# A change to a kernel

A Trainium2 kernel in Tile. Each change is traced through the code before it is run; then its result is given, and at the end why.

## The inputs

From the reference program:

~~~python
D_MODEL = 1024
BATCH = 1
SEQ = 1024
DEPTH = 2
MEM_LEN = 256
N_MIXERS = 3
HEAD_DIM = 64
N_MIX_HEADS = 12
MIX_WIDTH = N_MIX_HEADS * HEAD_DIM
N_MEM_HEADS = 4
MEM_WIDTH = N_MEM_HEADS * HEAD_DIM
OUT_WIDTH = MIX_WIDTH + MEM_WIDTH
Q_BLOCK = 128
MLA_Q_RANK = 256
MLA_KV_RANK = 128
MLA_NOPE_DIM = 64
MLA_ROPE_DIM = 32
MLA_QK_DIM = MLA_NOPE_DIM + MLA_ROPE_DIM
MLA_V_DIM = 64
ROPE_THETA = 10000.0
MOBA_BLOCK = 256
MOBA_TOPK = 3
D_FF = 2816
CONV_WIDTH = 3
EPS = 1e-6
POS_OFFSET_MAX = 1024
FOX_IN = 3 * MIX_WIDTH + N_MIX_HEADS + MEM_WIDTH
MLA_IN = MLA_Q_RANK + MLA_KV_RANK + MLA_ROPE_DIM + MEM_WIDTH
MOBA_IN = 3 * MIX_WIDTH + MEM_WIDTH
kernel_name = 'hybrid_fox_mla_moba_memxattn_convffn'
~~~

The reference program's inputs, by name, type and shape:

~~~text
x: float32 [1, 1024, 1024]
mem: float32 [1, 256, 1024]
positions: int32 [1, 1024]
norm_mix: float32 [2, 1024]
norm_ffn: float32 [2, 1024]
w_out: float32 [2, 1024, 1024]
mem_norm: float32 [1024]
w_mem_kv: float32 [1024, 512]
mem_q_gain: float32 [2, 64]
mem_k_gain: float32 [2, 64]
fox_w_in: float32 [1, 1024, 2572]
fox_b_f: float32 [1, 12]
fox_q_gain: float32 [1, 64]
fox_k_gain: float32 [1, 64]
mla_w_in: float32 [1, 1024, 672]
mla_qa_norm: float32 [1, 256]
mla_kva_norm: float32 [1, 128]
mla_w_q_up: float32 [1, 256, 1152]
mla_w_kv_up: float32 [1, 128, 1536]
mla_q_gain: float32 [1, 96]
mla_k_gain: float32 [1, 96]
moba_w_in: float32 [0, 1024, 2560]
moba_q_gain: float32 [0, 64]
moba_k_gain: float32 [0, 64]
ffn_w_up: float32 [2, 1024, 5632]
ffn_conv_w: float32 [2, 3, 5632]
ffn_conv_b: float32 [2, 5632]
ffn_w_down: float32 [2, 2816, 1024]
~~~

## The kernel

This version passes the check below. Parts that the changes do not touch are left out, as marked.

~~~python
from contextlib import ExitStack
import concourse.bass as bass
import concourse.tile as tile
from concourse import mybir
from concourse._compat import with_exitstack
F32 = mybir.dt.float32
F32R = mybir.dt.float32r
BF16 = mybir.dt.bfloat16
I32 = mybir.dt.int32
AF = mybir.ActivationFunctionType
OP = mybir.AluOpType
AX = mybir.AxisListType.X
PSUM = bass.MemoryType.PSUM
DRAM = bass.MemoryType.DRAM
P = 128
D = 1024
S = 1024
NT = S // P
ND = D // P
# ... lines 20 to 28 left out
NCH = DFF // P
# ... lines 30 to 62 left out
def hybrid_kernel(ctx: ExitStack, tc: tile.TileContext, A, out):
# ... lines 64 to 105 left out
    def open_pool(name, bufs, **kw):
        return tc.alloc_tile_pool(name=name, bufs=bufs, reuse_waits="tile", **kw)
    const = open_pool("const", 1)
    small = open_pool("small", 2)
# ... lines 110 to 135 left out
    b_f = const.tile([P, NH], F32, name="b_f")
    g_cols = const.tile([P, 16], F32, name="g_cols")
    def masks():
        nc.vector.tensor_copy(idb, ident)
        nc.gpsimd.memset(mS, 0.0)
        nc.gpsimd.affine_select(mS, mS, pattern=[[1, P]], compare_op=OP.is_ge, fill=NEG,
                                base=0, channel_multiplier=-1)
        nc.gpsimd.memset(mQ, 0.0)
        nc.gpsimd.affine_select(mQ, mQ, pattern=[[-1, 256]], compare_op=OP.is_ge, fill=NEG,
                                base=0, channel_multiplier=1)
        nc.gpsimd.memset(mQ[:, 128:256], NEG)
        nc.vector.tensor_copy(sel4, ones1[0:4, 0:1].to_broadcast([4, P]))
        nc.gpsimd.affine_select(sel4[:, 0:64], sel4[:, 0:64], pattern=[[0, 64]], compare_op=OP.is_ge, fill=0.0,
                                base=1, channel_multiplier=-1)
        nc.gpsimd.affine_select(sel4[:, 64:128], sel4[:, 64:128], pattern=[[0, 64]], compare_op=OP.is_ge, fill=0.0,
                                base=-2, channel_multiplier=1)
        nc.vector.tensor_copy(VHm[:, :, :, 64], ones1[:, 0:8].rearrange("p (a b) -> p a b", a=2))
    GAINS = [("fox_q", A["fox_q_gain"][0], HD, HD ** -0.5), ("fox_k", A["fox_k_gain"][0], HD, None),
             ("mem_q0", A["mem_q_gain"][0], HD, HD ** -0.5), ("mem_k0", A["mem_k_gain"][0], HD, None),
             ("mem_q1", A["mem_q_gain"][1], HD, HD ** -0.5), ("mem_k1", A["mem_k_gain"][1], HD, None),
             ("mla_q", A["mla_q_gain"][0], QK, QK ** -0.5), ("mla_k", A["mla_k_gain"][0], QK, None),
             ("qa0", A["mla_qa_norm"][0, 0:128], P, None), ("qa1", A["mla_qa_norm"][0, 128:256], P, None),
             ("kva", A["mla_kva_norm"][0], P, None)]
    GC = {g[0]: i for i, g in enumerate(GAINS)}
    def gains():
        rows = small.tile([16, P], F32, name="g_rows", bufs=1)
        nc.vector.memset(rows, 0.0)
        for i, (key, src, n, scale) in enumerate(GAINS):
            late(nc.sync.dma_start(rows[i:i + 1, 0:n], bass.AP(tensor=src.tensor, offset=src.offset, ap=[[0, 1], [1, n]])))
        px = psX()
        transpose(px[:, 0:16], rows, ident[:16, :16])
        nc.vector.tensor_copy(g_cols, px[:, 0:16])
        for i, (key, src, n, scale) in enumerate(GAINS):
            if scale is not None:
                nc.vector.tensor_scalar(g_cols[:, i:i + 1], g_cols[:, i:i + 1], scale, None, op0=OP.mult)
    def gc(key, n):
        i = GC[key]
        return g_cols[0:n, i:i + 1]
    def rsqrt(ss, n, width):
        v = small.tile([P, 32], F32, name="rs_v")[:, :width]
        y = small.tile([P, 32], F32, name="rs_y", bufs=6)[:, :width]
        t = small.tile([P, 32], F32, name="rs_t")[:, :width]
        nc.vector.tensor_scalar(v, ss, 1.0 / n, EPS, op0=OP.mult, op1=OP.add)
        nc.vector.tensor_scalar(y.bitcast(I32), v.bitcast(I32), -0.5, 1597463007.0, op0=OP.mult, op1=OP.add)
        for i in range(3):
            nc.vector.tensor_tensor(t, y, y, op=OP.mult)
            nc.vector.scalar_tensor_tensor(t, t, -0.5, v, op0=OP.mult, op1=OP.mult)
            nc.vector.scalar_tensor_tensor(y, t, 1.5, y, op0=OP.add, op1=OP.mult)
        return y
    def sumsq(acc, src, n):
        junk = small.tile([P, 1024], BF16, name="junk", bufs=1)
        nc.scalar.activation(junk[:, :n], src, AF.Square, accum_out=acc)
    class Norm:
        def __init__(self, src, gain):
            self.src, self.gain, self.r, self.h = src, gain, {}, {}
        def stats(self, *ts):
            ss = small.tile([P, 4], F32, name="n_ss", bufs=3)
            for i, t in enumerate(ts):
                sumsq(ss[:, i:i + 1], self.src(t), D)
            y = rsqrt(ss[:, :len(ts)], D, len(ts))
            for i, t in enumerate(ts):
                self.r[t] = y[:, i:i + 1]
        def scale(self, t, h):
            nc.vector.scalar_tensor_tensor(h, self.src(t), self.r[t], self.gain, op0=OP.mult, op1=OP.mult)
            self.h[t] = h
        def apply(self, t, hi, lo):
            ps = psS().rearrange("p (c i) -> p c i", c=ND)
            for c in range(ND):
                transpose(ps[:, c, :], self.h[t][:, c * P:(c + 1) * P], ident)
            copy("a", hi, ps)
            sub("v", lo, ps, hi.bitcast(F32))
    AHEAD = {0: (2, 3), 2: (4, 5), 4: (6, 7)}
    class Pools:
        pass
    pl = Pools()
    pl.turn = 0
    def slot(name="slot", dt=F32):
        return pl.slots.tile([P, 1024], dt, name=name, tag="slot")
    LATER = (8, 20, 22)
    EARLY = 6
# ... lines 216 to 225 stand in the diff
    SPAN = {"final2": 0.68, "final2m": 0.75, "max2m": (0.0, 0.75), "max2": (0.0, 0.68), "prep2": (0.25, 1.0), "prep1": (0.0, 0.2), "max1": (0.25, 0.7), "max1m": (0.25, 0.8), "final1": 0.8}
    def attention(heads, leads, offset=0, bg=None, fill={}):
        def maxpass(h):
            mA = small.tile([P, 12], F32, name="mA")
            def chunk(segs, n, col):
                px = psX()
                width = segs[0][2]
                for qt, k0, nk, off, mc, mw in segs:
                    mm(px[:, off:off + nk], h.max_q(qt), h.max_k(k0, nk), True, True)
                    if mw:
                        mm(px[:, off + mc:off + mc + mw], idb, mQ[:, :mw], False, True)
                nc.vector.tensor_reduce(mA[:, col:col + n],
                                        px[:, :n * width].rearrange("p (a b) -> p a b", a=n), axis=AX, op=OP.max)
            def final():
                if len(h.max_chunks) > 4:
                    nc.vector.tensor_tensor(mA[:, 4:8], mA[:, 4:8], mA[:, 8:12], op=OP.max)
                px = psX()
                transpose(px[:8, :P], mA[:, 0:8], ident)
                row = small.tile([8, P], F32R, name="mrow")
                nc.vector.tensor_scalar(row, px[:8, :P], -1.0, None, op0=OP.mult)
                nc.sync.dma_start(h.QA[h.mrow:h.mrow + 1, :].bitcast(F32), row.bitcast(F32))
            return [lambda c=c: chunk(*c) for c in h.max_chunks] + [final]
        def score_units(h, g):
            half, parts = h.groups[g]
            state = {}
            def part(i):
                if i == 0:
                    state["ps"] = psS()
                ps = state["ps"]
                kt, q0, n, off = parts[i]
                passes = h.passes(kt, q0, n)
                for j, (l, r) in enumerate(passes):
                    mm(ps[:, off:off + n], l, r, j == 0, j == len(passes) - 1)
                if h.causal and q0 == kt * P:
                    mm(ps[:, off:off + P], idb, mS, False, True)
                if i == len(parts) - 1:
                    pend.append((h, g, *probs(ps, off + n)))
            return [lambda i=i: part(i) for i in range(len(parts))]
        def probs(ps, w):
            pf = pl.pf.tile([P, 1024], F32, name="pf")[:, :w]
            ph = pl.p.tile([P, 1024], F32R, name="ph")[:, :w]
            plo = pl.p.tile([P, 1024], F32R, name="plo", bufs=pl.nplo)[:, :w]
            pl.turn += 1
            if pl.turn % pl.dve_turn:
                nc.scalar.activation(ph, ps[:, :w], AF.Exp)
                nc.scalar.activation(pf, ps[:, :w], AF.Exp)
            else:
                nc.scalar.activation(pf, ps[:, :w], AF.Exp)
                copy("v", ph, pf)
            sub("p", plo, pf, ph.bitcast(F32))
            return ph, plo
        def av_units(h, g, ph, plo):
            half, parts = h.groups[g]
            def hi(i):
                if i == 0 and (g == 0 or h.groups[g - 1][0] != half):
                    h.o[half] = psO()
                kt, q0, n, off = parts[i]
                c0 = q0 - half * 512
                vh, vl = h.v(kt)
                o = h.o[half]
                mm(o[:65, c0:c0 + n], vh, ph[:, off:off + n], i == 0 and (g == 0 or h.groups[g - 1][0] != half))
                mm(o[:64, c0:c0 + n], vl, ph[:, off:off + n], False)
            def lo(i):
                kt, q0, n, off = parts[i]
                c0 = q0 - half * 512
                vh, vl = h.v(kt)
                mm(h.o[half][:65, c0:c0 + n], vh, plo[:, off:off + n], False, True)
                if i == len(parts) - 1 and (g == len(h.groups) - 1 or h.groups[g + 1][0] != half):
                    evacuate(h, half)
            r = range(len(parts))
            return [lambda i=i: hi(i) for i in r], [lambda: [lo(i) for i in r]]
        def evacuate(h, half):
            if half == 0:
                h.oh = slot("oh")
                if h.row % 2 == 0:
                    pl.OT[h.row // 2] = h.oh
                    pl.sum[h.row // 2] = small.tile([16, P], F32, name="sums")
            copy("a" if h.causal else pl.ev, h.oh[:65, half * 512:half * 512 + 512], h.o[half][:65])
            if half == 1:
                r, b = divmod(h.row, 2)
# ... lines 306 to 320 left out
        def norm2(r, half):
            raw = pl.OT[r]
# ... lines 323 to 325 left out
            mul("v", raw[:, hs], raw[:, hs], px)
# ... lines 327 to 331 left out
        with tc.high_priority(offset=offset):
# ... lines 333 to 345 left out
        for i, h in enumerate(heads):
            pl.mark.append(tc.cur_priority)
            side = []
            def add(pieces, a, b):
                side.extend((a + (b - a) * j / len(pieces), f) for j, f in enumerate(pieces))
            if i + 1 < n:
                if leads[i + 1] == 2:
                    *chunks, final = rest if i else maxpass(heads[1])
                    add(chunks, *SPAN["max2" if h.causal else "max2m"])
                    side.append((SPAN["final2" if h.causal else "final2m"], final))
                else:
# ... lines 357 to 359 left out
                    side.append((SPAN["final1"], final))
# ... lines 361 to 363 left out
            if bg and i in bg:
                side.extend(bg[i])
            side.sort(key=lambda a: a[0])
            total = sum(2 * len(parts) + 1 for half, parts in h.groups)
            done = 0
            def step(unit):
# ... lines 370 to 372 left out
                while side and side[0][0] * total < done:
                    side.pop(0)[1]()
# ... lines 375 to 383 left out
            for f in side:
# ... lines 385 to 530 left out
    def out_proj(L, load_x, after, rest, raws, new_w):
        for half in range(2):
            hs = slice(half * 512, half * 512 + 512)
            W = {}
            with tc.high_priority(offset=0 if half else tc.cur_priority - pl.mark[-EARLY_W]):
                for i, r in enumerate(pl.order):
                    raw = raws.tile([P, 512], F32, name="wo_raw")
                    nc.sync.dma_start(raw, A["w_out"][L, r * P:(r + 1) * P, hs])
                    w = new_w(half, i).tile([P, 2, 512], F32R, name="wo_w")
                    split(w[:, 0], w[:, 1], raw, "a", "p" if i % 2 else "v")
# ... lines 541 to 573 left out
    class FFN:
# ... lines 575 to 579 left out
        def __init__(self, L, side):
            self.L, self.side, self.other = L, side, "left" if side == "right" else "right"
            self.rp, self.fc = open_pool("f_raw", 3, side=side), open_pool("f_const", 1, side=side)
            self.cw = self.fc.tile([P, 4, 2 * NCH], F32, name="cw")
# ... lines 584 to 586 left out
            self.x47, self.t1, self.t2, self.x03, self.hx = (open_pool(n, 1, side=side)
# ... lines 588 to 604 left out
        def load_up(self, c, j):
            raw = self.rp.tile([P, ND, P], F32, name="f_raw")
            col = j * DFF + c * P
            nc.sync.dma_start(raw, A["ffn_w_up"][self.L][:, col:col + P].rearrange("(c p) j -> p c j", p=P))
            self.raws[c, j] = raw
# ... lines 610 to 612 left out
        def make_sums(self, c, *names):
            b = self.blocks(c)
            s = self.sums.setdefault(c, {})
            for n in names:
                s[n] = self.sp.tile([P, 4, P], F32, name=f"f_{n}")
# ... lines 618 to 629 left out
            op = self.op.tile([P, 2, 4, P], F32R, name="f_op")
            split(op[:, 0], op[:, 1], src, "a", le)
            self.ops[c, k] = op
        def taps(self):
            L = self.L
            raw = self.cr.tile([P, S], F32, name="f_cv")[0:2 * NCH, 0:512].rearrange("p (a b) -> p a b", a=4)
            nc.scalar.dma_start(raw[:, 0:3, :], A["ffn_conv_w"][L].rearrange("k (c j) -> c k j", j=P))
            nc.scalar.dma_start(raw[:, 3, :], A["ffn_conv_b"][L].rearrange("(c j) -> c j", j=P))
            px = psB()
            for k in range(4):
                transpose(px[:, k * 44:(k + 1) * 44], raw[:, k, :], ident[:44, :44])
            copy("v", self.cw, px[:, :176].rearrange("p (a b) -> p a b", a=4))
        def block(self, name):
# ... lines 643 to 645 left out
            pool = open_pool("f_" + name, 1, side=self.other)
            self.pools.append(pool)
# ... lines 648 to 668 left out
            self.begun.add(acc)
            for d in range(4):
                for i, (x, y) in enumerate(((0, 0), (0, 1), (1, 0))):
                    mm(o, op[:, x, d], B[:, y, d], fresh and d == 0 and i == 0, d == 3 and i == 2)
        def behind(self, c, k):
            acc = self.acc
            tail, head = slice(512, 1024), slice(0, 512)
            def add(o, x, y):
                nc.vector.tensor_tensor(o, x, y, op=OP.add)
            if k == 1:
                self.p1 = self.pu.tile([P, 512], F32, name="f_p1")
                copy("a", self.p1, acc["a"])
            elif k == 6:
                self.u2 = self.pu.tile([P, 512], F32, name="f_u2", bufs=1)
                add(self.u2, acc["b"], self.p1)
            elif k == 2:
                self.cg = self.cr.tile([P, S], F32, name="f_cg")
                copy("a", self.cg[:, head], acc["a"])
            elif k == 7:
                self.u3 = self.pu.tile([P, 512], F32, name="f_u3", bufs=1)
                add(self.u3, acc["b"], self.p1)
                self.cv = self.cr.tile([P, S], F32, name="f_cv")
            elif k == 3:
                add(self.cg[:, tail], acc["c"], self.u2)
            self.done.add(k)
            for need, o, x in (({7, 5}, tail, "c"), ({7, 4}, head, "d")):
                if k in need and self.done >= need:
                    add(self.cv[:, o], acc[x], self.u3)
            if k in (4, 5, 7) and self.done >= {4, 5, 7}:
                self.val = self.conv(c, 1, self.cv)
            if k == 3:
                gate = self.conv(c, 0, self.cg)
                mul("v", self.val, gate, self.val)
                self.g[c] = self.val
                self.acc, self.begun, self.done = {}, set(), set()
        def conv(self, c, j, src):
            ch, cw = j * NCH + c, self.cw
            v = self.cvp.tile([P, S], F32, name="f_v")
            nc.scalar.activation(v, src, AF.Identity, bias=cw[:, 3, ch:ch + 1], scale=cw[:, 2, ch:ch + 1])
            for k in (1, 2):
                nc.vector.scalar_tensor_tensor(v[:, k:], src[:, :S - k], cw[:, 2 - k, ch:ch + 1], v[:, k:],
                                               op0=OP.mult, op1=OP.add)
            if j == 0:
                nc.scalar.activation(v, v, AF.Silu)
            return v
        def store(self, c):
            nc.sync.dma_start(g_d[c * P:(c + 1) * P, :], self.g.pop(c))
        def look(self, n):
            if n >= len(self.seq):
                return
            c, k = self.seq[n]
            i = n - 7 * c
            if i == (0 if c else 2):
                self.make_sums(c, "S1", "S2")
            self.make_op(c, k)
            if i == 2:
                self.make_sums(c, "S3", "S4")
            if i == (3 if c else 4) and c + 1 < NCH:
                self.load_up(c + 1, 0)
            if i == 5 and c + 2 < NCH:
                self.load_up(c + 2, 1)
        def run(self, finish):
            self.hx.release()
            self.op, self.sp, self.pu, self.cr = (open_pool(n, b, side=self.other) for n, b in
                                                  (("f_op", 6), ("f_S", 1), ("f_pu", 2), ("f_cr", 1)))
            self.B, self.g, self.pools = {}, {}, []
            self.acc, self.begun, self.done = {}, set(), set()
            self.seq = [(c, k) for c in range(NCH) for k in (self.ORDER if c else self.FIRST)]
            self.plan_down()
            pin[0] = True
            self.look(0)
            self.block("B11")
            self.taps()
            self.look(1)
            self.block("B21")
            self.look(2)
            def negated_T4():
                for u in range(4):
                    sub("pv"[u % 2], self.T2[:, u], X[u][:, 512:1024], self.T2[:, u])
                self.x03.release()
            def last_block():
                self.block("B22")
                self.x47.release()
                self.cvp = open_pool("f_v", 3, side=self.side)
            first = [(lambda: self.block("T2"), lambda: self.look(3)),
                     (negated_T4, lambda: self.block("T3"), lambda: self.look(4)),
                     (lambda: self.block("T4"), self.t2.release, lambda: self.look(5), lambda: self.look(6)),
                     (lambda: self.block("T1"), self.t1.release, lambda: self.look(7)),
                     (last_block, lambda: self.look(8)),
                     (lambda: self.look(9), lambda: self.look(10)),
                     (lambda: self.look(11),)]
            for n, (c, k) in enumerate(self.seq):
                self.product(c, k)
# ... lines 762 to 776 stand in the diff
            self.slots = [[pool.tile([P, S], F32, name=f"f_d{i}") for i in range(n)]
                          for pool, n in ((self.raw2, 10), (self.raw3, 8))]
            if self.side == "left":
# ... lines 780 to 794 stand in the diff
                    self.load_down(0, n, 1)
                load_x(range(4, NT))
            for n, (s, k, i) in enumerate(self.dseq):
                if (s, k, i) == (len(self.blocks_of) - 1, 3, 0):
                    self.p_tail = tc.cur_priority
                self.down(s, k, i, finish)
                self.dlook(n + 2)
            pin[0] = False
            for p in (xp, self.op2, self.raw3, self.dsum, self.raw2, self.op, self.fc, self.rp):
                p.release()
        DOWN = {1: ("A11", "B11", 0, True, (0, 0)), 5: ("S1", "T1", 1, True, (1, 1)), 6: ("S2", "T2", 0, False, (0, 1)),
                3: ("S4", "B22", 1, False, (0, 1)), 7: ("S3", "T3", 0, False, (1, 1)), 2: ("A12", "B21", 1, True, (0, 0)),
                4: ("A22", "T4", 0, False, (1, 0))}
        BLOCKS = (4, 4, 3)
        def plan_down(self):
            self.blocks_of, c = [], 0
            for n in self.BLOCKS:
                self.blocks_of.append([c + 2 * i for i in range(n)])
                c += 2 * n
            self.dseq = [(s, k, i) for s, cs in enumerate(self.blocks_of) for k in self.DOWN for i in range(len(cs))]
            self.dops, self.dT, self.D = {}, {}, {}
        def load_down(self, s, i, odd):
            if s >= len(self.blocks_of) or i >= len(self.blocks_of[s]):
# ... lines 818 to 825 stand in the diff
                dma = nc.sync.dma_start(raw, src[c * P:(c + 1) * P, :])
                self.D[s, i, odd, j] = raw
            return dma
        def operand(self, s, i, name, j):
            h0, h1 = slice(0, 512), slice(512, 1024)
            e, o = (self.D.get((s, i, odd, j)) for odd in range(2))
            if name in ("A11", "B11"):
                return e[:, h0]
            if name in ("A21", "B12", "S3", "T3"):
                return e[:, h1]
            if name in ("A12", "B21"):
                return o[:, h0]
            if name in ("A22", "B22"):
                return o[:, h1]
            return self.dT[s, i, j]
        def down_sums(self, s, k, i):
            g, w = ({n: self.operand(s, i, n, j) for n in names} if k != 1 else None
                    for j, names in enumerate((("A11", "A12", "A21", "A22"), ("B11", "B12", "B21", "B22"))))
            if k == 5:
                for j in range(2):
                    self.dT[s, i, j] = self.dsum.tile([P, 512], F32, name=f"f_D{j}")
            S_, T_ = (self.dT.get((s, i, j)) for j in range(2))
            if k == 5:
                nc.vector.tensor_tensor(S_, g["A21"], g["A22"], op=OP.add)
                sub("v", T_, w["B12"], w["B11"])
            elif k == 6:
                sub("v", S_, S_, g["A11"])
                sub("v", T_, w["B22"], T_)
            elif k == 3:
                sub("v", S_, g["A12"], S_)
            elif k == 7:
                sub("v", g["A21"], g["A11"], g["A21"])
                sub("v", w["B12"], w["B22"], w["B12"])
            elif k == 2:
                sub("v", T_, w["B21"], T_)
        def dsplit(self, n):
            s, k, i = self.dseq[n]
            out = []
            for j in range(2):
                src = self.operand(s, i, self.DOWN[k][j], j)
                hl = (self.op if n < 6 or n % 5 < 3 else self.op2).tile([P, 2, 4, P], F32R, name="f_op").rearrange(
                    "p a b c -> p a (b c)")
                split(hl[:, 0], hl[:, 1], src, "a", "v" if j and n % VD == 0 else "p")
                out.append(hl)
            self.dops[n] = out
            if k == 7:
                self.load_down(s + 1, i, 0)
# ... lines 873 to 884 stand in the diff
            N = len(self.blocks_of[s])
            aname, bname, st, start, (th, dh) = self.DOWN[k]
            if k == 1 and i == 0:
                two = [psS(), psS()]
                sets = [[t[:, a * 512:a * 512 + 512] for t in two for a in range(2)], [psB() for a in range(4)]]
                self.sets = sets[::-1] if s % 2 else sets
            last = s == len(self.blocks_of) - 1
            outer = last and k == 4
            if outer and i < N - 1:
                return
            hs = slice(dh * 512, dh * 512 + 512)
            ops = [self.dops.pop(m) for m in (range(n - N + 1, n + 1) if outer else (n,))]
            for u in range(4):
                ps = self.sets[st][u]
                for m, (G, W) in enumerate(ops):
                    for y, (a, b) in enumerate(((0, 0), (0, 1), (1, 0))):
                        mm(ps, G[:, a, u * P:(u + 1) * P], W[:, b], start and i == 0 and y == 0,
                           i == N - 1 and m == len(ops) - 1 and y == 2)
                if i == N - 1 and u % 2:
                    for v in (u - 1, u):
                        t = th * 4 + v
                        nc.vector.tensor_tensor(X[t][:, hs], X[t][:, hs], self.sets[st][v], op=OP.add)
                        if last and k in (2, 4):
                            finish(t)
    pl.slots = slots = open_pool("slots", 18)
    l0 = open_pool("l0", 1)
    mq0 = [l0.tile([P, NT, P], F32, name=f"mq{i}") for i in range(2)]
    cum = l0.tile([16, 2, S], F32R, name="cum")
    pl.OT, pl.sum, pl.rows = {}, {}, {}
    hp, wr, wp = open_pool("h0", 1), open_pool("w0r", 3), open_pool("w0", 10)
    Th, Tl = zip(*((hp.tile([P, ND, P], F32R, name=f"hTh{t}"), hp.tile([P, ND, P], F32R, name=f"hTl{t}"))
                   for t in range(NT)))
    fwin = A["fox_w_in"][0]
    def load_w(c, after=lambda d: None):
        W = []
        n = 256 if c == 6 else 396 if c == 0 else 384
        for d in range(ND):
            after(d)
            rows = fwin[d * P:(d + 1) * P, :]
            if c == 0:
                if d % 2 == 0:
                    two = slot("w0_raw").rearrange("p (c j) -> p c j", c=2)
                    rows = fwin[d * P:(d + 2) * P, :].rearrange("(c p) j -> p c j", p=P)
                    for i in range(2):
                        nc.sync.dma_start(two[:, i, :384].rearrange("p (a j) -> p a j", a=3),
                                          rows[:, i, :3 * MIX].rearrange("p (a j) -> p a j", a=3)[:, :, 0:P])
                    nc.sync.dma_start(two[:, :, 384:396], rows[:, :, 3 * MIX:3 * MIX + NH])
                raw = two[:, d % 2]
            else:
                raw = wr.tile([P, 384], F32, name="w_raw")
                if c == 6:
                    late(nc.sync.dma_start(raw[:, :n], rows[:, 3 * MIX + NH:FOX_IN]))
                else:
                    late(nc.sync.dma_start(raw.rearrange("p (a j) -> p a j", a=3),
                                           rows[:, :3 * MIX].rearrange("p (a j) -> p a j", a=3)[:, :, c * P:(c + 1) * P]))
            w = wp.tile([P, 2, 396], F32R, name="w_w")
            split(w[:, 0, :n], w[:, 1, :n], raw[:, :n], "a", "v" if d % 2 else "p")
            W.append((w[:, 0, :n], w[:, 1, :n]))
        return W
    def project(W, t):
        n = W[0][0].shape[1]
        pb = psB()
        mm3(pb[:, :n], [u for d in range(ND) for u in ((Th[t][:, d], W[d][0]), (Th[t][:, d], W[d][1]),
                                                       (Tl[t][:, d], W[d][0]))])
        return pb
    xt = [slot("xt") for t in range(NT)]
    gain0 = slot("gain0")
    norm0 = Norm(lambda t: xt[t], gain0)
    def load_x(t):
        late(nc.sync.dma_start(xt[t], x_d[t * P:(t + 1) * P, :]))
    load_x(0)
    row_bcast(gain0, A["norm_mix"][0], D)
    norm0.stats(0)
    fz = small.tile([P, NT, NH], F32, name="fz", bufs=1)
    QKV = []
    def pair(c, W, extra=()):
        extra = list(extra)
        q, k, v = slot("q"), slot("k"), slot("v")
        ss = small.tile([P, NT, 4], F32, name="ss")
        for t in range(NT):
# ... lines 965 to 989 left out
    class Memory:
# ... lines 991 to 1002 left out
        def apply(self, t):
            if t == 0:
                self.mT = [[slot("mT", F32R).rearrange("p (c i) -> p c i", c=ND) for t in range(2)] for i in range(2)]
            self.norm.apply(t, self.mT[0][t], self.mT[1][t])
        def products(self, c):
            if c == 0:
                self.ps = psS()
            if c % 2 == 0:
                self.raw = slot("wm_raw")
                nc.sync.dma_start(self.raw.rearrange("p (c j) -> p c j", c=2),
                                  A["w_mem_kv"][c * P:(c + 2) * P, :].rearrange("(c p) j -> p c j", p=P))
            w = slot("wm", F32R)
            split(w[:, 0:512], w[:, 512:1024], self.raw[:, (c % 2) * 512:(c % 2) * 512 + 512], "a", "v")
            for t in range(2):
                for i, (l, r) in enumerate(((self.mT[0][t][:, c], w[:, 0:512]), (self.mT[0][t][:, c], w[:, 512:1024]),
                                            (self.mT[1][t][:, c], w[:, 0:512]))):
                    mm(self.ps[:, t * 512:(t + 1) * 512], l, r, c == 0 and i == 0, c == ND - 1 and i == 2)
# ... lines 1020 to 1033 left out
        def pieces(self):
            return ([lambda t=t: self.apply(t) for t in range(2)] + [lambda c=c: self.products(c) for c in range(ND)] +
# ... lines 1036 to 1062 left out
    def mem_q_norm(ssm, tiles, t0=0, n=NT, eng="pp"):
# ... lines 1064 to 1085 left out
    for t in range(NT):
        if t == 2:
            p_last = tc.cur_priority
# ... lines 1089 to 1096 left out
    qkp, vp = open_pool("qk0", 1), open_pool("v0", 3)
    pl.pf, pl.p, pl.nplo = open_pool("pf0", 2), open_pool("p0", 3), 3
# ... lines 1099 to 1114 left out
    rest = attention(fox + mem, [2] * 16, offset=tc.cur_priority - p_last)
    for p in (pl.p, pl.pf, vp, qkp, l0):
        p.release()
    ffn = FFN(0, "right")
# ... lines 1119 to 1122 left out
    raws, wp = open_pool("wo_r", 2), open_pool("wo", 12)
# ... lines 1124 to 1128 left out
    def spill(t):
        nc.sync.dma_start(x1_d[t * P:(t + 1) * P, :], X[t])
        p_fin.append(tc.cur_priority)
    ffn.run(spill)
    l1 = open_pool("l1", 1)
# ... lines 1134 to 1136 left out
    qkA, hp, xtp, w1 = open_pool("qkA", 1), open_pool("h1", 2), open_pool("xt1", 4), open_pool("w1", 8)
# ... lines 1138 to 1140 left out
    def early(p):
        return tc.high_priority(offset=max(tc.cur_priority - p, 0))
# ... lines 1143 to 1145 left out
    for t in range(2):
        Th[t], Tl[t] = hp.tile([P, ND, P], F32R, name="h1Th"), hp.tile([P, ND, P], F32R, name="h1Tl")
    w1r = open_pool("w1_r", 3, side="right")
    with early(ffn.p_tail):
# ... lines 1150 to 1153 left out
        for d in range(ND):
            raw = w1r.tile([P, N1 + N2], F32, name="w1_raw")
            nc.sync.dma_start(raw, mwin[d * P:(d + 1) * P, :])
            w = w1.tile([P, 2, N1 + N2], F32R, name="w1_w")
            split(w[:, 0], w[:, 1], raw, "a", "v" if d % 2 else "p")
            W.append(w)
    w1r.release()
    pl.slots = slots = open_pool("slots1", 9, side="right")
    pl.OT, pl.sum, pl.rows = {}, {}, {}
    lt = open_pool("lt", 1, side="right")
    LTh = lt.tile([P, 3, S], F32R, name="LTh")
    LTl = lt.tile([P, 3, S], F32R, name="LTl")
    tmp, gw = open_pool("tmp", 2, side="right"), open_pool("gw", 1, side="right")
    gpools, vpools = [open_pool("gA", 1, side="right")], [open_pool("vA", 1, side="right")]
# ... lines 1168 to 1201 left out
    class Group:
# ... lines 1203 to 1205 left out
        def begin(self):
            g = self.g
            raw = tmp.tile([P, 768], F32, name="g_raw", tag="t")[:, :640]
            nc.sync.dma_start(raw[:, 0:384].rearrange("p (c j) -> p c j", c=2),
                              wq[:, g * 192:(g + 1) * 192].rearrange("(c p) j -> p c j", p=P))
            nc.sync.dma_start(raw[:, 384:640], wkv[:, g * 256:(g + 1) * 256])
            self.w = gw.tile([P, 2, 640], F32R, name="g_w")
            split(self.w[:, 0], self.w[:, 1], raw, "a", "p")
# ... lines 1214 to 1283 left out
    def project1(t, a, n):
        pb = psB()
        mm3(pb[:, :n], [u for d in range(ND) for u in ((Th[t][:, d], W[d][:, 0, a:a + n]),
# ... lines 1287 to 1347 left out
    def swap():
# ... lines 1349 to 1353 left out
        pl.pf, pl.p, pl.nplo = open_pool("pf1", 2), open_pool("p1", 3), 3
        pl.pools = [open_pool("gB", 1), open_pool("vB", 2), open_pool("qkB", 1)]
        gpools.append(pl.pools[0])
        vpools.append(pl.pools[1])
        qk_set(pl.pools[2], 1)
# ... lines 1359 to 1363 left out
    at = {r: i for i, r in enumerate(ORDER)}
# ... lines 1365 to 1389 left out
    def turn_over():
        for p in (vpools[0], gpools[0], gw, tmp, lt):
            p.release()
        late_pools.extend((open_pool("ot1", 4, side="right"), open_pool("wo1_r", 2, side="right"),
                           open_pool("wo1", 4, side="right")))
# ... lines 1395 to 1408 left out
    for p in pl.pools[::-1] + [pl.p, pl.pf, qkA, l1]:
# ... lines 1410 to 1414 left out
    wB = open_pool("wo2", 8)
# ... lines 1416 to 1443 left out
~~~

## The check

Each version is built for the chip and then run in the instruction-level simulator with its race detector on. The run must end, and the outputs must be finite and agree with the reference within bounds. A version can fail by a data race, a semaphore race, a deadlock, NaN or inf, wrong values, a read of memory that it has not written, or a refusal by the build. The simulator fills memory that was never written with NaN and refuses most reads of bytes that still belong to an earlier tile. Tile gives a tile its slot at its first write; tiles of one tag take their slots in the order in which the code first writes them, while other ready work may be reordered; a deadlock over slots is found when the kernel is built.

## Change 1, to the kernel above

~~~diff
--- before.py
+++ after.py
@@ -216,10 +216,8 @@
     GEND = 0.1
     VE = "vp"
     VD = 3
-    PEND = 5
     TURN2 = (6, 2)
     G1 = 1.5
-    XO = range(NT - 1, -1, -1)
     EARLY_W = 1
     EV = ("v", "a")
     TURN = (3, 4)
@@ -762,15 +760,19 @@
                 self.behind(c, k)
                 for f in first[n] if n < 7 else (lambda: self.look(n + self.LOOK),):
                     f()
-                if n == len(self.seq) - PEND:
-                    p_end = tc.cur_priority
                 if c and n - 7 * c == 2:
                     self.store(c - 1)
-                if n == len(self.seq) - 5:
+                if n == len(self.seq) - 6:
                     self.load_down(0, 0, 0)
+                    self.rp2 = open_pool("f_r4", 1, side=self.side)
+                    self.load_down(0, 1, 0)
+                if n == len(self.seq) - 4:
+                    p_end = tc.cur_priority
                     self.dlook(0)
+                if n == len(self.seq) - 3:
+                    self.dlook(1)
             self.store(NCH - 1)
-            for p in self.pools[::-1] + [self.cr, self.pu, self.sp, self.cvp]:
+            for p in self.pools[::-1] + [self.cr, self.pu, self.sp, self.rp2, self.cvp]:
                 p.release()
             self.raw2, self.dsum, self.raw3, self.op2 = (open_pool(n, b, side=self.other) for n, b in
                                                          (("f_even", 1), ("f_DS", 4), ("f_odd", 1), ("f_op2", 4)))
@@ -780,15 +782,14 @@
                 self.slots = [s[::-1] for s in self.slots]
             self.turn = list(TURN2)
             xp = open_pool("f_x", 1, side=self.side)
-            for t in XO:
+            for t in range(NT) if self.side == "right" else range(NT - 1, -1, -1):
                 X[t] = xp.tile([P, D], F32, name=f"f_x{t}")
             def load_x(ts):
                 for t in ts:
                     nc.sync.dma_start(X[t], xr_d[t * P:(t + 1) * P, :])
             with tc.high_priority(offset=tc.cur_priority - p_end):
-                for n in range(1, len(self.blocks_of[0])):
+                for n in range(2, len(self.blocks_of[0])):
                     dma = self.load_down(0, n, 0)
-                self.dlook(1)
             with tc.high_priority(offset=tc.cur_priority - p_end), tc.issue_after(dma.ins):
                 load_x(range(4))
                 for n in range(len(self.blocks_of[0])):
@@ -818,8 +819,9 @@
                 return
             c = self.blocks_of[s][i] + odd
             for j, src in enumerate((g_d, A["ffn_w_down"][self.L])):
-                if c == 0:
-                    raw = self.rp.tile([P, ND, P], F32, name="f_raw").rearrange("p a b -> p (a b)")
+                if c == 0 or c == 2:
+                    pool = self.rp2 if c and j else self.rp
+                    raw = pool.tile([P, ND, P], F32, name="f_raw").rearrange("p a b -> p (a b)")
                 else:
                     raw = self.slots[odd][self.turn[odd] % len(self.slots[odd])]
                     self.turn[odd] += 1
@@ -873,12 +875,9 @@
             if k == 4:
                 self.load_down(s + 1, i, 1)
         def dlook(self, n):
-            if n == 0:
-                self.dsplit(0)
-                return
             if n < len(self.dseq):
                 self.dsplit(n)
-            if n + 2 < len(self.dseq):
+            if 4 <= n + 2 < len(self.dseq):
                 self.down_sums(*self.dseq[n + 2])
         def down(self, s, k, i, finish):
             n = self.dseq.index((s, k, i))
~~~

### Trace

1. The diff in order.
- `PEND` and `XO` go.
- `run`: `load_down(0, 0, 0)` moves from `len - 5` to `len - 6`. A one-slot pool `f_r4` (`self.rp2`) opens there, and `load_down(0, 1, 0)` follows. `p_end` and `dlook(0)` are at `len - 4`, `dlook(1)` at `len - 3`.
- Release list: `self.rp2` comes before `self.cvp`.
- X order depends on side. The prioritised even loads start at i = 2, and `dlook(1)` leaves that block.
- `load_down`: c = 0 and c = 2 use `rp`, except that c = 2 with j = 1 uses `rp2`.
- `dlook`: sums only for n + 2 >= 4.

2. Names. `TURN2`, `EARLY_W` and `VD` stay. The printed uses of `PEND` and `XO` are both replaced. `self.rp2` is set between the two `load_down` calls; c = 0 never reads it, and c = 2 reads it after it is set. No missing name shows.

3. Is `rp` free at `len - 6`? NCH = 22, so the sequence has 154 products and `len - 6` is 148. `first[6]` calls `look(11)`, which matches LOOK = 5, so at n = 148 the call `look(153)` runs before the loads. The last `load_up` calls are (21, 1) at i = 5 of c = 19 and (21, 0) at i = 3 of c = 20. The three `f_raw` slots then take g0, w0 and g2 once the up readers are done, and those readers are already in the code. g_d rows for c = 0 and c = 2 were stored long before. This closes.

4. Operand slots. `f_op` has 6 slots in `self.op`. `dsplit(0)` at n = 150 and `dsplit(1)` at n = 151 take two each. They reuse slots of products already issued in the code, and later up operands were all written by `look(153)`. No cycle comes from this.

5. The `dlook` condition. n = 0 and n = 1 skip sums for dseq[2] and dseq[3], which are k = 1, where `down_sums` does nothing. n = 2 runs dseq[4] = (0, 5, 0), the first k = 5. Nothing is lost.

6. Even slots. The turn starts at 6 over 10 tiles. Stage 0 takes 6, 7 (c = 4) and 8, 9 (c = 6). Stage 1 takes 0 to 7, with 6, 7 at i = 3. That load is emitted inside `dsplit` for k = 7, i = 3, after c = 4's last even reader (k = 7, i = 2). Stage 2 takes 8, 9, 0, 1, 2, 3, whose readers also come earlier. Odd slots keep their 8-tile turn. No hazard there.

7. Stack order. On `self.side` the order is rp, fc, then (after x47, t1, t2, x03, hx are gone) cvp with 3 x 4 KiB, then rp2 with 4 KiB. Releasing rp2 before cvp is last-in, first-out. Afterwards `xp = open_pool("f_x", 1, side=self.side)` starts where cvp started and takes 8 x 4 KiB, which covers the 16 KiB of cvp plus rp2. By the two X orders, the tile over rp2 works out as X[4] on either side, if tiles are laid out in creation order.

8. Does anything read the rp2 tile after that release? `self.D[0, 1, 0, 1]` holds w2. `dlook(1)` reads only its h0 half before the release. `down_sums` for (0, 5, 1) reads `w["B12"]` and `w["B11"]`. (0, 7, 1) does `sub("v", w["B12"], w["B22"], w["B12"])`, a write in place. `dsplit(17)`, for k = 7 and i = 1, reads T3 = `e[:, h1]`. All of these are issued by `self.dlook(n + 2)` in the down loop, after rp2's release and after xp opens. Previously c = 2 lived in `self.slots`, whose pool `raw2` is released at the end of `run`.

9. What follows? A tile's release depends on all its accessors, so the X[t] on those bytes cannot be first written until `dsplit(17)` has read w2. Is X[t] needed earlier? With X[4]: k = 5, i = 3 (n = 7) runs `nc.vector.tensor_tensor(X[t][:, hs], X[t][:, hs], self.sets[st][v], op=OP.add)` with th = 1 and st = 1. This waits for X[4]'s load. k = 3 uses set 1 again (n = 12 to 15), so its matmuls into that bank wait for this add's read.

10. Can `dsplit(17)` run without the k = 3 products? Each n takes two `f_op` tiles. From n = 6, n % 5 < 3 selects `self.op` (6 slots), otherwise `self.op2` (4). n = 12, 15, 16 and 17 use `op`; n = 13 and 14 use `op2`. The blocked k = 3 keeps the tiles of n = 12 and 15, n = 16 takes the remaining two, and n = 17 needs n = 12's. First writes follow code order within a tag, so reordering cannot help. The cycle is X[4] load -> w2 release -> `dsplit(17)` -> slot of n = 12 -> k = 3 matmul -> add on X[4] -> X[4] load.

11. Does the layout assumption matter? If the overlapping tile were one of X[0..3], the k = 1 add would stall and k = 6 (n = 8 to 11) could not use set 0. n = 8 and 9 fill `op2`, so n = 13 waits, and with n = 10, 11 and 12 filling `op`, n = 15 waits as well. n = 17 is again behind them. Any of the eight X tiles closes the cycle.

12. Space. rp2 adds 4 KiB at the end of the up phase; the pool sizes there are partly left out, so no total can be formed.

13. Weighing. The late use of the rp2 tile is certain on every schedule and already present in the first FFN. With releases that wait on every accessor, it becomes a slot cycle found at build. If the builder instead bound the release at the `release()` call, the same fault would appear as a read of bytes owned by X, or as a refusal. The forecast is a deadlock.

Verdict before the run: it deadlocks (chance of passing: 5 in 100).

### Result

The version deadlocked.

~~~text
DeadlockException: Deadlock detected!
Tile f_op_10481 (needed by I-10482, InstTensorCopy from kernel.py::70) is waiting for a slot of tag 'f_op' (without tag= or offset=, a tile's tag is its name) of pool 'f_op2' (bufs=4); all of that tag's slots are held by f_op_10376, f_op_10379, f_op_10400, f_op_10403.
Tile f_op_10520 (needed by I-10521, InstTensorCopy from kernel.py::70) is waiting for a slot of tag 'f_op' (without tag= or offset=, a tile's tag is its name) of pool 'f_op' (bufs=6); all of that tag's slots are held by f_op_10420, f_op_10423, f_op_10439, f_op_10442, f_op_10458, f_op_10461.
Tile f_D1_10845 (needed by I-10847, InstTensorTensor from kernel.py::76) is waiting for a slot of tag 'f_D1' (without tag= or offset=, a tile's tag is its name) of pool 'f_DS' (bufs=4); all of that tag's slots are held by f_D1_10251, f_D1_10273, f_D1_10295, f_D1_10321.
If the tiles on a line above must be live at the same time, raise bufs= for their tag or give some of them another tag.
  line 1439, in kernel: with _tile.TileContext(nc, schedule_with_timeline_sim=True) as tc:
~~~

## Trying a fix

Steps 8 and 11 found it. `f_op2` held by 10376 to 10403 fits n = 8 and 9, `f_op` held by 10420 to 10461 fits n = 10 to 12; 10481 and 10520 fit n = 13 and 15. `f_D1_10845` waits behind them. `self.rp2` must outlive `xp`, beneath it.

~~~diff
--- before.py
+++ after.py
@@ -748,4 +748,5 @@
                 self.block("B22")
                 self.x47.release()
+                self.rp2 = open_pool("f_r4", 1, side=self.side)
                 self.cvp = open_pool("f_v", 3, side=self.side)
             first = [(lambda: self.block("T2"), lambda: self.look(3)),
@@ -765,5 +766,4 @@
                 if n == len(self.seq) - 6:
                     self.load_down(0, 0, 0)
-                    self.rp2 = open_pool("f_r4", 1, side=self.side)
                     self.load_down(0, 1, 0)
                 if n == len(self.seq) - 4:
@@ -773,5 +773,5 @@
                     self.dlook(1)
             self.store(NCH - 1)
-            for p in self.pools[::-1] + [self.cr, self.pu, self.sp, self.rp2, self.cvp]:
+            for p in self.pools[::-1] + [self.cr, self.pu, self.sp, self.cvp]:
                 p.release()
             self.raw2, self.dsum, self.raw3, self.op2 = (open_pool(n, b, side=self.other) for n, b in
@@ -802,5 +802,5 @@
                 self.dlook(n + 2)
             pin[0] = False
-            for p in (xp, self.op2, self.raw3, self.dsum, self.raw2, self.op, self.fc, self.rp):
+            for p in (xp, self.rp2, self.op2, self.raw3, self.dsum, self.raw2, self.op, self.fc, self.rp):
                 p.release()
         DOWN = {1: ("A11", "B11", 0, True, (0, 0)), 5: ("S1", "T1", 1, True, (1, 1)), 6: ("S2", "T2", 0, False, (0, 1)),
~~~

With `f_r4` below `f_v`, `xp` opens above w2 and no X tile waits for `dsplit(17)`. Releasing `xp`, then `rp2`, keeps the stack order. The up phase holds the same 4 KiB as in the failing version. The down phase holds 4 KiB more, about 177 KiB in the FFN pools, against likely 189 KiB in the up phase. A later fault hidden by the deadlock remains possible. Chance of passing: 86 in 100.

The patched version passed the check.

The run confirms that the deadlock goes once w2's bytes stay out of `xp`, and that the patched pools fit; it was not run on a chip. The patch cures the fault and keeps the early loads. It gives up 4 KiB from `last_block` to the end of `run`. "must outlive `xp`, beneath it" is too strong: keeping w2 in a pool on the other side would also do, if it fits. The 189 KiB rests on left-out block sizes.

## Why change 1 failed

By the terms of the check, tiles of one tag are first written in code order, so their slots are granted in that order. That a tile laid over released bytes waits for every reader of the old tile fits `reuse_waits="tile"` in `open_pool`, and the two runs bear it out. Before the change both c = 2 tiles lay in `self.slots`, whose even pool `self.raw2` is released only after `xp`, so no X tile covered w2 while the down loop still read it.

On a chip. The build stops while the instructions are being ordered, so no program exists and nothing reaches a chip.

The trace in hindsight. The forecast was right. Steps 8 and 11 decided it: w2 is read up to `dsplit(17)`, but its pool is released before `xp` opens, and the X tile over it is needed earlier.

Step 7 is false where it gives X[4] "on either side". In creation order, counted from where `cvp` started, the 12 KiB of `cvp` take three X tiles, so the fourth lies over `rp2`: X[3] when the side is right, X[4] when it is left. The first FFN is on the right.

Step 10 is therefore not the printed stall. A cycle through X[4] would leave an `f_op` waiter earlier in code order than the `f_op2` waiter, whereas the message has the `f_op2` waiter first. Step 11's alternative fits in counts and id order.

The result settles step 13's doubt: releases waited on accessors. The space that step 12 left open was enough in the patched version, which holds `rp2` for longer.

To carry over. When a tile is moved into a pool that is released earlier, list every later reader of that tile, including later in-place updates, before accepting where the pool is released. Then check whether the pool opened over its bytes feeds work those readers wait for.
